# A change to a kernel

A Trainium2 kernel in raw Bass. Each change is traced through the code before it is run; then its result is given, and at the end why.

## The inputs

From the reference program:

~~~python
D_MODEL = 1024
BATCH = 1
SEQ = 512
DEPTH = 1
DA_HEADS = 8
DA_HEAD_DIM = 64
DA_V_DIM = 2 * DA_HEAD_DIM
DA_QK_WIDTH = DA_HEADS * 2 * DA_HEAD_DIM
DA_V_WIDTH = DA_HEADS * DA_V_DIM
DA_Q_BLOCK = 128
SSD_D_INNER = 2 * D_MODEL
SSD_HEAD_DIM = 64
SSD_HEADS = SSD_D_INNER // SSD_HEAD_DIM
SSD_GROUPS = 4
SSD_HEADS_PER_GROUP = SSD_HEADS // SSD_GROUPS
SSD_D_STATE = 128
SSD_BC_WIDTH = SSD_GROUPS * SSD_D_STATE
SSD_XBC_WIDTH = SSD_D_INNER + 2 * SSD_BC_WIDTH
SSD_CONV = 4
SSD_CHUNK = 256
DT_MIN = 0.001
DT_MAX = 0.1
N_BRANCHES = 2
IN_SPLITS = (DA_QK_WIDTH, DA_QK_WIDTH, DA_V_WIDTH, SSD_D_INNER, SSD_XBC_WIDTH, SSD_HEADS, N_BRANCHES * D_MODEL)
IN_WIDTH = sum(IN_SPLITS)
PEER_N_KEYS = 128
PEER_N_EXPERTS = PEER_N_KEYS * PEER_N_KEYS
PEER_HEADS = 8
PEER_TOPK = 16
PEER_QUERY_DIM = 256
PEER_HALF_DIM = PEER_QUERY_DIM // 2
PEER_TOKEN_BLOCK = 512
ALPHA = (2 * DEPTH) ** 0.25
BETA = (8 * DEPTH) ** -0.25
EPS = 1e-5
DEPTH_2 = 2
CHUNK = 64
N_MIXERS = 2
NEG = -1e30
def setup_inputs(seed=0):
    out = dict(first_inputs(seed))
    for name, value in second_inputs(seed + 1).items():
        if name != "x":
            out[name + "_2"] = value
    return out
def setup_inputs(seed=0):
    import zlib
    import numpy as np
    out = dict(_drawn_inputs(seed))
    spreads = {}
    factors = {'b_ada': 5.397,
     'conv_b': 8.0,
     'd_skip': 8.0,
     'ssd_norm_w': 6.539,
     'lambda_q1': 5.484,
     'lambda_k1': 8.0,
     'lambda_q2': 8.0,
     'lambda_k2': 8.0,
     'da_subln_w': 7.525,
     'rw_w2_2': 8.0,
     'rw_a0_2': 8.0,
     'rw_k_k_2': 8.0,
     'rw_k_a_2': 8.0,
     'rw_gn_w_2': 8.0,
     'rw_gn_b_2': 23.952,
     'ml_conv_b_2': 8.0,
     'ml_b_i_2': 64.0,
     'ml_hn_w_2': 8.0}
    for name, (base, spread) in spreads.items():
        noise = np.random.default_rng([zlib.crc32(name.encode()), seed]).standard_normal(out[name].shape)
        drawn = base * np.exp(spread * noise) if base else spread * noise
        out[name] = jnp.asarray(drawn.astype(out[name].dtype))
    for name, factor in factors.items():
        out[name] = (out[name] * factor).astype(out[name].dtype)
    return out
~~~

## The kernel

This version passes the check below. Parts that the changes do not touch are left out, as marked.

~~~python
from contextlib import ExitStack
import numpy as np
import concourse.bass as bass
from concourse import mybir
ALU = mybir.AluOpType
ACT = mybir.ActivationFunctionType
AX_X = mybir.AxisListType.X
F32 = mybir.dt.float32
F32R = mybir.dt.float32r
I32 = mybir.dt.int32
U32 = mybir.dt.uint32
P = 128
S = 512
D = 1024
KT = D // P
TB = S // P
# ... lines 17 to 22 left out
SSD_TILES = 16
SSD_GROUPS = 4
SSD_HEADS = 32
# ... lines 26 to 39 left out
def ds(start, n):
    return bass.ds(start, n)
class Chain:
    def __init__(self, eng, sem):
        self.eng, self.sem, self.n = eng, sem, 0
    def restart(self):
        self.eng.sem_clear(self.sem)
        self.n = 0
# ... lines 48 to 53 left out
        self.nc, self.name, self.sems, self.ctx = nc, name, [], ExitStack()
# ... lines 55 to 57 left out
    def sb(self, name, shape, dt=F32):
        return self.ctx.enter_context(self.nc.sbuf_tensor(f"{self.name}_{name}", shape, dt))
    def ps(self, name, shape, dt=F32):
        return self.ctx.enter_context(self.nc.psum_tensor(f"{self.name}_{name}", shape, dt))
    def sem(self, name):
        s = self.ctx.enter_context(self.nc.semaphore(f"{self.name}_{name}"))
        self.sems.append(s)
        return s
# ... lines 66 to 74 left out
        last = nc.tensor.matmul(out, w[:, k], x[:, k], start=(k == 0), stop=(k == n - 1))
# ... lines 76 to 80 left out
        last = nc.tensor.matmul(out, w[1][:, k], x[0][:, k], start=False, stop=(k == n - 1))
# ... lines 82 to 88 left out
        vec_loaded, x_loaded, made, chain_s, v_s = (ph.sem(n) for n in ("vec_loaded", "x_loaded", "made", "chain", "vchain"))
        act_s, silu_done, stepped, summed, biased = (ph.sem(n) for n in (
            "act", "silu_done", "stepped", "summed", "biased"))
# ... lines 92 to 94 left out
        acc, direct = ph.ps("acc", [P, 512]), ph.ps("direct", [P, 512])
# ... lines 96 to 215 left out
        ins = nc.vector.scalar_tensor_tensor(out=acc if k < KT - 1 else part, in0=w[:, k], scalar=csil[:, k:k + 1],
                                             in1=acc, op0=ALU.mult, op1=ALU.add)
# ... lines 218 to 223 left out
        last = nc.tensor.matmul(out[:, n:n + 1], part[:, n * P:(n + 1) * P], C.ones[:, 0:1], start=True, stop=True)
    return last
PIECES = 24
# ... lines 227 to 235 left out
    at = 48 * layer
# ... lines 237 to 241 left out
    for tb in range(TB):
        ins = nc.tensor.matmul(out[:, tb:tb + 1], sq[:, tb * P:(tb + 1) * P], C.ones[:, 0:1], start=(first and tb == 0),
                               stop=(last and tb == TB - 1))
# ... lines 245 to 251 left out
    for tb in range(TB):
        at = slice(tb * P, (tb + 1) * P)
        ins = nc.tensor.matmul(out[:, at], row[:, at], C.ident[:], start=True, stop=True)
# ... lines 255 to 258 left out
        ins = nc.vector.scalar_tensor_tensor(out=x, in0=u[:, n:n + S], scalar=taps(n, col), in1=x,
                                             op0=ALU.mult, op1=ALU.add)
# ... lines 261 to 266 left out
        self.index = {(name, j): n for n, (name, j, _) in enumerate(order)}
# ... lines 268 to 287 left out
    first = sum(counts[:i])
# ... lines 289 to 345 left out
def branches_phase(nc, io, C, late):
    R = Rounds(branch_rounds())
    W = branch_tiles()
    BANKS, SLOTS = 7, 2
# ... lines 350 to 364 left out
        chain_s = ph.sem("chain")
        xh, xl = ph.sb("xh", [P, KT, S], F32R), ph.sb("xl", [P, KT, S], F32R)
        wf = ph.sb("wf", [P, 2, KT, P])
        wh, wl = ph.sb("wh", [P, SLOTS, KT, P], F32R), ph.sb("wl", [P, SLOTS, KT, P], F32R)
# ... lines 369 to 372 left out
        rows = ph.sb("rows", [P, 4, S])
# ... lines 374 to 386 left out
        logits = ph.sb("logits", [P, 2, S])
# ... lines 388 to 390 left out
        ea, at = flat[:, 0:20 * P], flat[:, 20 * P:30 * P]
        t0, t1, dt, cum, one = (yo[0:32, 0], yo[0:32, 1], yo[0:32, 2], yo[0:32, 3], sqb[0:32])
# ... lines 393 to 672 left out
                def exps(p, qb):
                    act.wait_ge(max_ready, 4 * p + qb + 1)
                    for j in range(2):
                        u_n = 2 * qb + j
                        nc.scalar.activation(probs(qb)[:, j], probs(qb)[:, j], ACT.Exp, bias=nb[:, u_n:u_n + 1],
                                             scale=SCALE, accum_out=sums[:, u_n:u_n + 1]).then_inc(soft, 1)
# ... lines 679 to 933 left out
    for sb in range(TB):
        last = nc.vector.tensor_scalar(e[:, cb_slice(sb)], rows[:, sb * P:S], col(sb), 0.0, ALU.subtract, ALU.min)
# ... lines 936 to 939 left out
def mix_phase(nc, io, C, late):
    W = MIX_TILES
    T = len(W)
    BANKS, SLOTS, STAGE, RING, PARTS, LAG = 5, 2, 4, 3, 4, 3
    SOURCES = KT + SSD_TILES
# ... lines 945 to 951 left out
    with Phase(nc, "mix") as ph:
# ... lines 953 to 961 left out
        xh, xl = ph.sb("xh", [P, SOURCES, S], F32R), ph.sb("xl", [P, SOURCES, S], F32R)
        wf = ph.sb("wf", [P, 2, KT, P])
        wh, wl = ph.sb("wh", [P, SLOTS, KT, P], F32R), ph.sb("wl", [P, SLOTS, KT, P], F32R)
# ... lines 965 to 976 left out
        with ph.block() as block:
# ... lines 978 to 1094 left out
            def _(dve):
# ... lines 1096 to 1108 left out
                def take(t):
                    kind, i, half = W[t]
# ... lines 1111 to 1160 left out
def split_residual_phase(nc, C, name, weights, layer, part, src):
    SLOTS = 2
    with Phase(nc, name) as ph:
# ... lines 1164 to 1166 left out
        xh, xl = ph.sb("xh", [P, KT, S], F32R), ph.sb("xl", [P, KT, S], F32R)
        wf = [out_weights(C, r) for r in range(SLOTS)]
        wh, wl = ph.sb("wh", [P, SLOTS, KT, P], F32R), ph.sb("wl", [P, SLOTS, KT, P], F32R)
        sq, total = ph.sb("sq", [P, 2, S]), ph.sb("total", [P, S])
        acc = ph.ps("acc", [P, SLOTS, S])
# ... lines 1172 to 1244 left out
def first_block(nc, io, C):
    setup_phase(nc, io, C)
    with nc.semaphore("branches_done") as late:
# ... lines 1248 to 1250 left out
HEADS_PEER, TOPK = 8, 16
def top16(nc, link, values, work, best, index):
    link(nc.vector.max(best[:, 0:8], values))
    link(nc.vector.match_replace(work, best[:, 0:8], values, -1e30))
# ... lines 1255 to 1268 stand in the diff
        return None, t - 2 * HEADS_PEER
    return (2 * i + m, None) if m < QUERY_TILES else (None, HEAD_EXPERTS * i + m - QUERY_TILES)
# ... lines 1271 to 1278 stand in the diff
        loaded = [ph.sem(f"loaded{r}") for r in range(2)]
        act_stored = [ph.sem(f"act_stored{r}") for r in range(2)]
        gates_stored = [ph.sem(f"gates_stored{r}") for r in range(2)]
        act_loaded = [ph.sem(f"act_loaded{r}") for r in range(A_RING)]
# ... lines 1283 to 1286 left out
        (x_high, x_low, w_high, w_low, projected, evicted, scored, score_kept, selected, exp_in, exp_out, turned,
         sel_kept, rows_ready, crossed, gates_kept, weighted, wt_high, wt_low) = (ph.sem(n) for n in names)
        piece_loaded = [ph.sem(f"piece_loaded{r}") for r in range(2)]
        stepped, columns_s = ph.sem("stepped"), ph.sem("columns")
        (centered, squared, summed, rooted, scaled, grown, y_done, x_new, averaged, recentered, resquared, resummed,
         rerooted, final, finished, added, totalled) = (ph.sem(n) for n in (
# ... lines 1293 to 1308 stand in the diff
        index = ph.sb("index", [P, TB, 2, TOPK], U32)
        index_f = ph.sb("index_f", [P, TB, 2, TOPK])
        pwork = ph.sb("pwork", [P, TOPK * TOPK])
        top, soft = ph.sb("top", [P, TB, TOPK]), ph.sb("soft", [P, TB, TOPK])
        where = ph.sb("where", [P, TB, TOPK], U32)
        rank = ph.sb("rank", [P, 2, TB, TOPK], U32)
# ... lines 1315 to 1331 stand in the diff
            if c < 8:
                return parts[:, c]
# ... lines 1334 to 1345 stand in the diff
                sp.dma_start(keys[:], io["keys"]).then_inc(keys_loaded, 16)
# ... lines 1347 to 1355 left out
                def store_act(t):
                    e = peer_tile(t)[1]
                    if e is not None:
                        sp.wait_ge(evicted, t + 1 + BANKS)
                        sp.dma_start(io["acts"][e], aout[:, e % 2]).then_inc(act_stored[e % 2], 16)
                def store_gates(b):
                    sp.wait_ge(gates_kept, (b + 1) * (GATE_BLOCK // GROUP) + 2)
                    sp.dma_start(io["gates"][b], gout[:, b % 2]).then_inc(gates_stored[b % 2], 16)
# ... lines 1364 to 1382 left out
                for t in range(SCORE_TILES, SCORE_TILES + LAG):
# ... lines 1384 to 1386 left out
                    if t == SCORE_TILES + 1:
                        for r in range(2):
                            sp.wait_ge(gates_stored[r], 16 * (BLOCKS // 2))
                        for e in range(A_RING - 1):
                            load_weights(e)
                for e in range(P):
                    if e + A_RING - 1 < P:
# ... lines 1394 to 1411 stand in the diff
                act.sem_inc(score_kept, 1)
                act.sem_inc(gates_kept, 2)
                def w_highs(t):
# ... lines 1415 to 1417 left out
                    nc.scalar.activation(wh[:, t % SLOTS], wf[:, t % 2], ACT.Copy).then_inc(w_high, 1)
                def evict(t):
                    query, e = peer_tile(t)
                    act.wait_ge(projected, t + 1)
# ... lines 1422 to 1440 stand in the diff
                def keep_gates(n):
                    b, m = divmod(n, GATE_BLOCK // GROUP)
                    act.wait_ge(crossed, n + 1 + 2)
                    if m == 0 and b >= 2:
                        act.wait_ge(gates_stored[b % 2], 16 * (b // 2))
                    nc.scalar.activation(gout[:, b % 2].rearrange("p i t -> p t i")[:, GROUP * m:GROUP * m + GROUP],
                                         cross[:, n % 2], ACT.Copy).then_inc(gates_kept, 1)
# ... lines 1448 to 1454 left out
                nc.scalar.activation(deviation, banks[:, 7], ACT.Sqrt, scale=1.0 / D, bias=C.eps_ln[:]).then_inc(rooted, 1)
                w_highs(1)
                for k in range(KT):
# ... lines 1458 to 1463 stand in the diff
                        act.wait_ge(projected, SCORE_TILES + e - 1)
                    nc.scalar.activation(twh[:, e % 2], wts[:, e % 2], ACT.Copy).then_inc(wt_high, 1)
                for t in range(SCORE_TILES + 1):
                    if t == SCORE_TILES:
                        weight_high(0)
                    if t + 3 < SCORE_TILES + 2:
                        w_highs(t + 3)
# ... lines 1471 to 1484 stand in the diff
                for e in range(P):
                    if e:
# ... lines 1487 to 1492 stand in the diff
                        act.wait_ge(resummed, k - 3)
                    nc.scalar.activation(sq[:, k % 4], C.X[:, k], ACT.Square).then_inc(resquared, 1)
                act.wait_ge(resummed, KT)
                nc.scalar.activation(deviation, banks[:, 3], ACT.Sqrt, scale=1.0 / D, bias=C.eps_ln[:]).then_inc(rerooted, 1)
                for k in range(KT):
# ... lines 1498 to 1500 left out
                    nc.scalar.activation(sq[:, k % 4] if k else sq_total, C.X[:, k], ACT.Square, bias=C.v("ln2_b", k)
                                         ).then_inc(finished, 1)
# ... lines 1503 to 1524 stand in the diff
                                                            start=True, stop=True)
                                last.then_inc(scored, 1)
                def cross_group(n, slot):
                    pe.wait_ge(rows_ready, n + 1)
                    pe.wait_ge(gates_kept, n + 1)
                    for r in range(GROUP):
                        last = nc.tensor.matmul(cross[:, slot, r], second[:, GROUP * slot + r],
                                                first[:, GROUP * slot + r], start=True, stop=True)
                    last.then_inc(crossed, 1)
                def add_values(e, slot, begin=False, end=False):
# ... lines 1535 to 1546 stand in the diff
                        last.then_inc(projected, 1)
# ... lines 1548 to 1552 left out
                for k in range(KT):
                    pe.wait_ge(squared, k + 1)
# ... lines 1555 to 1570 stand in the diff
                    for m in range(SLOTS):
                        score_tile(SLOTS * i + (GATE_AT + m), m)
                        for n in range(2):
                            cross_group(2 * SLOTS * i + (2 * m + n), n)
# ... lines 1575 to 1581 stand in the diff
                with pe.Fori(1, P // SLOTS - 1) as i:
                    for m in range(SLOTS):
# ... lines 1584 to 1589 stand in the diff
                last.then_inc(averaged, 1)
                pe.wait_ge(stepped, 12 * KT)
# ... lines 1592 to 1605 left out
            def _(dve):
                link = Chain(dve, chain_s)
                def low(k):
# ... lines 1609 to 1630 left out
                for k in range(KT):
                    dve.wait_ge(grown, k + 1)
                    nc.vector.tensor_scalar(C.X[:, k], C.X[:, k], ln[:, 3, k:k + 1], None, ALU.add).then_inc(grown, 1)
# ... lines 1634 to 1652 stand in the diff
                    nc.vector.tensor_tensor(soft[:], top[:], top[:, :, 0:1].broadcast_to([P, TB, TOPK]), ALU.subtract
                                            ).then_inc(exp_in, 1)
                    at = ds(i * TOPK, TOPK)
                    for j in range(2):
                        link(nc.vector.tensor_tensor(pairs, rank_f[:, j].unsqueeze(3).broadcast_to(grid),
                                                     C.iota[:, 0:TOPK].unsqueeze(1).unsqueeze(1).broadcast_to(grid),
                                                     ALU.is_equal))
# ... lines 1660 to 1683 stand in the diff
                    if e >= 2:
                        dve.wait_ge(wt_low, e - 1)
                    split = "p (b t) -> p b t"
                    nc.vector.tensor_tensor(wts[:, e % 2].rearrange(split, t=GATE_BLOCK),
                                            ain[:, e % A_RING].rearrange(split, t=GATE_BLOCK),
                                            gin[e // 4 % 2][:, :, e % 4], ALU.mult).then_inc(weighted, 1)
                weights(0)
                for e in range(P):
                    if e + 1 < P:
                        weights(e + 1)
# ... lines 1694 to 1699 stand in the diff
                        if k % 4 == 0:
                            dve.wait_ge(piece_loaded[n % 2], 16 * (n // 2 + 1))
                        if k:
                            dve.wait_ge(stepped, KT * c + k)
                        ada_step(nc, part_of(c), part_of(c), C.H[:, 4 * (n % 2) + k % 4], C.csil[:, 8:16], k
# ... lines 1705 to 1712 stand in the diff
                dve.wait_ge(averaged, 1)
# ... lines 1714 to 1732 left out
                nc.vector.tensor_copy(C.ssq[:], banks[:, 5, 0:TB])
FF_TILES = 22
# ... lines 1735 to 1742 stand in the diff
def swiglu_phase(nc, io, C, layer):
    with Phase(nc, f"ff{layer}") as ph:
        BANKS, SLOTS = 4, 2
# ... lines 1746 to 1751 left out
        stepped, columns_s, chain_s = (ph.sem(n) for n in ("stepped", "columns", "chain"))
        hid_h, hid_l = ph.sb("hid_h", [P, FF_TILES, S], F32R), ph.sb("hid_l", [P, FF_TILES, S], F32R)
        xh, xl = ph.sb("xh", [P, KT, S], F32R), ph.sb("xl", [P, KT, S], F32R)
        wf = ph.sb("wf", [P, SLOTS, KT, P])
        wh, wl = ph.sb("wh", [P, SLOTS, KT, P], F32R), ph.sb("wl", [P, SLOTS, KT, P], F32R)
# ... lines 1757 to 1759 left out
        acc = ph.ps("acc", [P, BANKS, S])
        asum, mods = ph.ps("asum", [P, 2, ADA_CHUNK]), ph.ps("mods", [P, 48])
        spare = ph.ps("spare", [P, S])
        row, sq, total, tmp = prod[:, 0], act_sb, prod[:, 0], C.H
        ssum = spare[:, 0:TB]
        def pieces(at):
            n = PIECES * (at - 2) // 18
            end = PIECES * (at - 1) // 18
# ... lines 1768 to 1770 left out
        def source(u):
# ... lines 1772 to 1774 left out
            first, count = DOWN_PARTS[n]
# ... lines 1776 to 1963 left out
def rwkv_project_phase(nc, io, C, rkv, wl, al, gl, gl2):
    TILES, SLOTS, BANKS, STAGE, RING = 24, 2, 4, 4, 12
# ... lines 1966 to 1974 left out
        wh, wt = ph.sb("wh", [P, SLOTS, KT, P], F32R), ph.sb("wt", [P, SLOTS, KT, P], F32R)
        ws = ph.sb("ws", [P, KT, 288])
        stage = ph.sb("stage", [P, STAGE, S])
        xh, xl = ph.sb("xh", [P, RING, S], F32R), ph.sb("xl", [P, RING, S], F32R)
        acc = ph.ps("acc", [P, BANKS, S])
# ... lines 1980 to 1983 left out
        row, spread = rkv[:, 8], acc[:, BANKS - 1]
# ... lines 1985 to 2147 left out
def rwkv_heads_phase(nc, io, C, rkv, wl, al, gl, gl2):
    R = Rounds(rwkv_order())
    BANKS = 5
# ... lines 2151 to 2158 left out
        chain_s = ph.sem("chain")
# ... lines 2160 to 2499 left out
                    link(nc.vector.tensor_tensor_scan(buf("cum", j), C.carry[:], buf("sgw", j), 0.0, ALU.mult, ALU.add))
# ... lines 2501 to 2672 left out
def mlstm_phase(nc, io, C):
    R = Rounds(mlstm_rounds())
    W = mlstm_tiles()
    BANKS, SLOTS = 8, 2
# ... lines 2677 to 2679 left out
    with Phase(nc, "ml") as ph:
# ... lines 2681 to 2688 left out
        chain_s = ph.sem("chain")
        xh, xl = ph.sb("xh", [P, KT, S], F32R), ph.sb("xl", [P, KT, S], F32R)
        oh, ol = ph.sb("oh", [P, KT, S], F32R), ph.sb("ol", [P, KT, S], F32R)
        wf = ph.sb("wf", [P, 2, KT, P])
        wh, wl = ph.sb("wh", [P, SLOTS, KT, P], F32R), ph.sb("wl", [P, SLOTS, KT, P], F32R)
# ... lines 2694 to 2704 left out
        row, total, tmp = frow[:, 0], frow[:, 0], gate
# ... lines 2706 to 2708 left out
        li, fx, t, f, ng, m, one, em = (flat[0:8, n * S:(n + 1) * S] for n in range(8))
# ... lines 2710 to 2717 left out
        with ph.block() as block:
# ... lines 2719 to 2929 left out
                def exps(h):
                    act.wait_ge(shifted, h + 1)
                    nc.scalar.activation(e[:, buf(h)], e[:, buf(h)], ACT.Exp).then_inc(exp_done, 1)
# ... lines 2933 to 3010 left out
            def _(dve):
# ... lines 3012 to 3083 left out
                def low(kk):
# ... lines 3085 to 3155 left out
def final_phase(nc, io, C):
    with Phase(nc, "final") as ph:
# ... lines 3158 to 3160 left out
        row = ph.sb("row", [P, S])
# ... lines 3162 to 3186 left out
def second_block(nc, io, C):
    with ExitStack() as ctx:
        def sb(name, shape):
            return ctx.enter_context(nc.sbuf_tensor(name, shape, F32))
        rkv = sb("rkv", [P, 24, S])
        wl, al, gl, gl2 = sb("wl", [64, S]), sb("al", [64, S]), sb("gl", [P, S]), sb("gl2", [32, S])
# ... lines 3193 to 3199 left out
class Consts:
    def __init__(self, nc, ctx):
        def sb(name, shape, dt=F32):
            return ctx.enter_context(nc.sbuf_tensor(name, shape, dt))
        self.X, self.H = sb("X", [P, KT, S]), sb("H", [P, KT, S])
# ... lines 3205 to 3207 left out
        self.ones, self.ones_bd, self.ident = sb("ones", [P, P]), sb("ones_bd", [P, P]), sb("ident", [P, P])
# ... lines 3209 to 3211 left out
        self.iota = sb("iota", [P, P])
# ... lines 3213 to 3218 stand in the diff
        col = 48 * layer + 8 * part + k
# ... lines 3220 to 3222 left out
        C = Consts(nc, ctx)
        first_block(nc, io, C)
        second_block(nc, io, C)
def tiles(w, n=P):
    rows, cols = w.shape
# ... lines 3228 to 3230 left out
def layouts(i):
# ... lines 3232 to 3234 left out
    arrays = {
# ... lines 3236 to 3241 left out
        "w_out": tiles(i["w_out"][0]),
# ... lines 3243 to 3248 stand in the diff
        v = np.asarray(v).reshape(-1)
        return np.concatenate([v, np.zeros(P - v.size, v.dtype)])[:, None]
    conv, mlc = i["conv_w"][0], i["ml_conv_w_2"][0]
    parts = {
# ... lines 3253 to 3296 left out
    io = {k: nc.dram_tensor(f"in_{k}", a.shape, mybir.dt.from_np(a.dtype), kind="ExternalInput").ap()
          for k, a in arrays.items()}
    io["out"] = nc.dram_tensor("out_x", (P, KT, S), F32, kind="ExternalOutput").ap()
    for name, shape in SCRATCH.items():
        io[name] = nc.dram_tensor(name, shape, F32).ap()
# ... lines 3302 to 3305 left out
~~~

## The check

Each version is built for the chip and then run in the instruction-level simulator with its race detector on. The run must end, and the outputs must be finite and agree with the reference within bounds. A version can fail by a data race, a semaphore race, a deadlock, NaN or inf, wrong values, a read of memory that it has not written, or a refusal by the build. The simulator fills memory that was never written with NaN and refuses most reads of bytes that still belong to an earlier tile.

## Change 1, to the kernel above

~~~diff
--- before.py
+++ after.py
@@ -1255,14 +1255,38 @@
     link(nc.vector.max(best[:, 8:16], work))
     link(nc.vector.max_index(index[:, 0:8], best[:, 0:8], values))
     link(nc.vector.max_index(index[:, 8:16], best[:, 8:16], work))
-HEAD_TILES = 8
+HEAD_TILES = 10
 QUERY_TILES = 2
 HEAD_EXPERTS = HEAD_TILES - QUERY_TILES
 GATE_AT = HEADS_PEER * HEAD_TILES + 8
-GATE_TILES = 64
+GATE_TILES = 48
 SCORE_TILES = 144
 GATE_BLOCK = 32
 GROUP = 4
+DENSE = S - P
+DENSE_BLOCKS = DENSE // P
+SLOTS_TOKEN = HEADS_PEER * TOPK
+U_RING = V_RING = 4
+SIDE_DOTS = 8
+V_FROM = 17
+SIDE_SPLIT = 96
+def selection_dots(i):
+    return range(SIDE_DOTS * (i - 1), SIDE_DOTS * i) if i else range(0)
+GATE_DOTS = SIDE_DOTS * (HEADS_PEER - 1)
+VALUE_DOTS = GATE_DOTS + GATE_TILES + SCORE_TILES - GATE_AT - GATE_TILES
+def value_row_tile(j):
+    return V_FROM + j * (P - V_FROM - 1) // SLOTS_TOKEN
+def gathers_behind(t):
+    found = []
+    for j in range(SLOTS_TOKEN):
+        i, m = divmod(j, SIDE_DOTS)
+        at = HEAD_TILES * (i + 1) + m + (3 if m < U_RING else 5) if j < GATE_DOTS else j + 32
+        if at == t:
+            found.append(("u", j))
+    for j in range(SLOTS_TOKEN):
+        if SCORE_TILES + (value_row_tile(j - V_RING) + 4 if j >= V_RING else V_FROM - 1) == t:
+            found.append(("v", j))
+    return found
 def peer_tile(t):
     i, m = divmod(t, HEAD_TILES)
     if i >= HEADS_PEER:
@@ -1271,8 +1295,8 @@
 def peer_phase(nc, io, C):
     SLOTS, BANKS = 4, 2
     TILES = SCORE_TILES + P
-    GROUPS = S // GROUP
-    BLOCKS = S // GATE_BLOCK
+    GROUPS = DENSE // GROUP
+    BLOCKS = DENSE // GATE_BLOCK
     A_RING = 4
     with Phase(nc, "peer") as ph:
         keys_loaded = ph.sem("keys_loaded")
@@ -1293,16 +1317,19 @@
             "centered", "squared", "summed", "rooted", "scaled", "grown", "y_done", "x_new", "averaged", "recentered",
             "resquared", "resummed", "rerooted", "final", "finished", "added", "totalled"))
         ln = ph.sb("ln", [P, 4, KT])
-        chain_s = ph.sem("chain")
+        chain_s, tabled = ph.sem("chain"), ph.sem("tabled")
+        u_loaded, v_loaded = C.u_loaded, C.v_loaded
+        listed, side_made, side_turned, dotted, side_act, v_added, act_y, dve_y, y_turned = (ph.sem(n) for n in (
+            "listed", "side_made", "side_turned", "dotted", "side_act", "v_added", "act_y", "dve_y", "y_turned"))
         parts = ph.sb("parts", [P, 8, ADA_CHUNK])
         xh, xl = ph.sb("xh", [P, KT, S], F32R), ph.sb("xl", [P, KT, S], F32R)
         wf = ph.sb("wf", [P, 2, KT, P])
         wh, wl = ph.sb("wh", [P, SLOTS, KT, P], F32R), ph.sb("wl", [P, SLOTS, KT, P], F32R)
-        twh, twl = ph.sb("twh", [P, 2, S], F32R), ph.sb("twl", [P, 2, S], F32R)
-        aout = ph.sb("aout", [P, 2, S])
+        twh, twl = ph.sb("twh", [P, 2, DENSE], F32R), ph.sb("twl", [P, 2, DENSE], F32R)
+        aout = ph.sb("aout", [P, 2, DENSE])
         keys = ph.sb("keys", [P, 2, P])
         q = C.H[:, 0:2]
-        s = C.H[:, 2:4].rearrange("p j (b n) -> p j b n", n=P)
+        s = [C.H[:, n:n + 2].rearrange("p j (b n) -> p j b n", n=P) for n in (2, 6)]
         pairs = C.H[:, 4:6].rearrange("p j (b x y) -> p (j b) x y", x=TOPK, y=TOPK)
         work = ph.sb("work", [P, P])
         best = ph.sb("best", [P, TB, 2, TOPK])
@@ -1315,17 +1342,23 @@
         rank_f = ph.sb("rank_f", [P, 2, TB, TOPK])
         total = ph.sb("total", [P, TB])
         chosen = ph.sb("chosen", [P, TB, 3, HEADS_PEER * TOPK])
-        sel = ph.sb("sel", [P, 3, S])
+        sel = ph.sb("sel", [P, 2, DENSE])
         first, second = ph.sb("first", [P, 2 * GROUP, P]), ph.sb("second", [P, 2 * GROUP, P])
         gout = ph.sb("gout", [P, 2, P, GATE_BLOCK])
         words = gout[:].rearrange("p b i t -> p (b i t)")
-        gin = [words[:, 2048 * r:2048 * r + 2048].rearrange("p (b i t) -> p b i t", i=4, t=GATE_BLOCK)
+        gin = [words[:, 4 * DENSE * r:4 * DENSE * r + 4 * DENSE].rearrange("p (b i t) -> p b i t", i=4, t=GATE_BLOCK)
                for r in range(2)]
-        ain = words[:, 4096:4096 + A_RING * S].rearrange("p (r n) -> p r n", n=S)
-        wts = words[:, 6144:6144 + 2 * S].rearrange("p (r n) -> p r n", n=S)
+        ain = words[:, 8 * DENSE:8 * DENSE + A_RING * DENSE].rearrange("p (r n) -> p r n", n=DENSE)
+        wts = words[:, 12 * DENSE:12 * DENSE + 2 * DENSE].rearrange("p (r n) -> p r n", n=DENSE)
+        rows = ph.sb("rows", [P, 2, D])
+        side = rows[:, 0].rearrange("p (k n) -> p k n", n=P)
+        eid = ph.sb("eid", [P, SLOTS_TOKEN], U32)
+        araw, ag, wside = (ph.sb(n, [P, SLOTS_TOKEN]) for n in ("araw", "ag", "wside"))
+        u_rows, v_rows = io["u_rows"], io["v"].rearrange("a p d -> (a p) d")
         sq = words[:, 0:4 * S].rearrange("p (r n) -> p r n", n=S)
         deviation, inverse, sq_total = (words[:, n * S:(n + 1) * S] for n in (4, 5, 6))
         ORDER = (2, 3, 4, 5, 6, 7, 0, 1)
+        PAIRS_Y = (2, 3, 4, 5, 0, 1)
         banks = ph.ps("y", [P, KT, S])
         tables = (first, second)
         def part_of(c):
@@ -1334,12 +1367,21 @@
             c, h = divmod(c - 8, 2)
             return tables[c][:, 4 * h:4 * h + 4].rearrange("p a n -> p (a n)")
         def step_at(e):
-            n = e - 8
+            n = e - 24
             return n if 0 <= n < 12 * KT else None
         acc = banks[:, 0:2]
         sc = banks[:, 2:4].rearrange("p j (b n) -> p j b n", n=P)
         cross = banks[:, 4:6].rearrange("p j (b n) -> p j b n", n=P)
-        turn_banks = [sc[:, 0], sc[:, 1], banks[:, 6].rearrange("p (b n) -> p b n", n=P)]
+        turn_banks = [sc[:, 0], cross[:, 0], sc[:, 1]]
+        iota_p, gate_p = banks[:, 2, 0:P], banks[:, 3, 0:DENSE]
+        side_p = banks[:, 6:8].rearrange("p a n -> p (a n)")
+        y_sb = C.H[:]
+        def u_row(j):
+            r = j % U_RING
+            return parts[:, 2 * r:2 * r + 2].rearrange("p a n -> p (a n)")
+        def v_row(j):
+            r = j % V_RING
+            return rows[:, r] if r < 2 else words[:, 6144 + D * (r - 2):6144 + D * (r - 1)]
         with ph.block() as block:
             @block.sync
             def _(sp):
@@ -1394,18 +1436,41 @@
                         load_weights(e + A_RING - 1)
                     if e + SLOTS < P:
                         load(SCORE_TILES + e + SLOTS)
-                    if e % 4 == 1 and (e - 5) // 4 in range(PIECES):
-                        n = (e - 5) // 4
+                    if e % 4 == 1 and (e - 21) // 4 in range(PIECES):
+                        n = (e - 21) // 4
                         if n >= 2:
                             sp.wait_ge(stepped, 4 * (n - 1))
                         sp.dma_start(C.H[:, 4 * (n % 2):4 * (n % 2) + 4], ada_piece(io, 1, n)
                                      ).then_inc(piece_loaded[n % 2], 16)
             @block.gpsimd
             def _(pool):
+                def gather_u(j):
+                    pool.wait_ge(listed, j // TOPK + 1)
+                    if j >= U_RING:
+                        pool.wait_ge(dotted, j - U_RING + 1)
+                    nc.gpsimd.indirect_dma_start(out=u_row(j), out_offset=None, in_=u_rows,
+                                                 in_offset=bass.IndirectOffsetOnAxis(ap=eid[:, j:j + 1], axis=0)
+                                                 ).then_inc(u_loaded[j % U_RING], 16)
+                def gather_v(j):
+                    if j == 0:
+                        pool.wait_ge(side_turned, 1)
+                    if j == 2:
+                        for r in range(2):
+                            pool.wait_ge(gates_stored[r], 16 * (BLOCKS // 2))
+                    if j >= V_RING:
+                        pool.wait_ge(v_added, j - V_RING + 1)
+                    nc.gpsimd.indirect_dma_start(out=v_row(j), out_offset=None, in_=v_rows,
+                                                 in_offset=bass.IndirectOffsetOnAxis(ap=eid[:, j:j + 1], axis=0)
+                                                 ).then_inc(v_loaded[j % V_RING], 16)
                 for t in range(TILES):
                     pool.wait_ge(w_high, t + 1)
                     nc.gpsimd.tensor_tensor(wl[:, t % SLOTS], wf[:, t % 2], wh[:, t % SLOTS], ALU.subtract
                                             ).then_inc(w_low, 1)
+                    for kind, j in gathers_behind(t):
+                        if kind == "u":
+                            gather_u(j)
+                        else:
+                            gather_v(j)
             @block.scalar
             def _(act):
                 act.sem_inc(evicted, BANKS)
@@ -1422,19 +1487,20 @@
                     if e is None:
                         if query < 2:
                             act.wait_ge(x_low, KT)
+                            act.wait_ge(side_made, KT)
                         else:
                             act.wait_ge(scored, 2 * (query // 2))
                         nc.scalar.activation(q[:, query % 2], acc[:, t % BANKS], ACT.Copy).then_inc(evicted, 1)
                     else:
                         if e >= 2:
                             act.wait_ge(act_stored[e % 2], 16 * (e // 2))
-                        nc.scalar.activation(aout[:, e % 2], acc[:, t % BANKS], ACT.Gelu).then_inc(evicted, 1)
+                        nc.scalar.activation(aout[:, e % 2], acc[:, t % BANKS, 0:DENSE], ACT.Gelu).then_inc(evicted, 1)
                 def keep_scores(i):
-                    if i:
-                        act.wait_ge(selected, i)
+                    if i >= 2:
+                        act.wait_ge(selected, i - 1)
                     for j in range(2):
                         act.wait_ge(scored, 2 * i + j + 1)
-                        nc.scalar.activation(s[:, j], sc[:, j], ACT.Copy).then_inc(score_kept, 1)
+                        nc.scalar.activation(s[i % 2][:, j], sc[:, j], ACT.Copy).then_inc(score_kept, 1)
                 def exps(i):
                     act.wait_ge(exp_in, i + 1)
                     nc.scalar.activation(soft[:], soft[:], ACT.Exp).then_inc(exp_out, 1)
@@ -1458,6 +1524,12 @@
                     act.wait_ge(scaled, k + 1)
                     nc.scalar.activation(xh[:, k], C.H[:, k], ACT.Identity, bias=ln[:, 1, k:k + 1]).then_inc(x_high, 1)
                 w_highs(2)
+                for k in range(KT):
+                    nc.scalar.activation(side[:, k], C.H[:, k, DENSE:S], ACT.Identity, bias=ln[:, 1, k:k + 1]
+                                         ).then_inc(side_made, 1)
+                def side_gelu(a, b):
+                    act.wait_ge(dotted, b)
+                    nc.scalar.activation(ag[:, a:b], araw[:, a:b], ACT.Gelu).then_inc(side_act, 1)
                 def weight_high(e):
                     act.wait_ge(weighted, e + 1)
                     if e >= 2:
@@ -1471,14 +1543,15 @@
                     if t >= 1:
                         evict(t - 1)
                     i, m = divmod(t, HEAD_TILES)
-                    if m == 2 and 1 <= i <= HEADS_PEER:
-                        exps(i - 1)
                     if m == 4 and i < HEADS_PEER:
                         keep_scores(i)
+                    if m == 5 and 1 <= i <= HEADS_PEER:
+                        exps(i - 1)
                     if t == GATE_AT:
-                        for n in range(3):
+                        for n in range(2):
                             act.wait_ge(turned, n + 1)
-                            nc.scalar.activation(sel[:, n], turn_banks[n], ACT.Copy).then_inc(sel_kept, 1)
+                            nc.scalar.activation(sel[:, n], turn_banks[n][:, 0:DENSE_BLOCKS], ACT.Copy
+                                                 ).then_inc(sel_kept, 1)
                     if GATE_AT < t <= GATE_AT + GATE_TILES:
                         for n in range(2):
                             keep_gates(2 * (t - 1 - GATE_AT) + n)
@@ -1487,6 +1560,14 @@
                         weight_high(e)
                     if e + 2 < P:
                         w_highs(SCORE_TILES + e + 2)
+                    if e == 1:
+                        side_gelu(0, SIDE_SPLIT)
+                    if e == 20:
+                        side_gelu(SIDE_SPLIT, SLOTS_TOKEN)
+                act.wait_ge(stepped, 12 * KT)
+                for n in range(0, len(PAIRS_Y), 2):
+                    act.wait_ge(y_done, n + 1)
+                    nc.scalar.activation(y_sb[:, PAIRS_Y[n]], banks[:, PAIRS_Y[n]], ACT.Copy).then_inc(act_y, 1)
                 for k in range(KT):
                     act.wait_ge(recentered, k + 1)
                     if k >= 4:
@@ -1503,22 +1584,23 @@
                     nc.scalar.activation(C.X[:, k], C.X[:, k], ACT.Identity, bias=C.v("ln2_b", k))
             @block.tensor
             def _(pe):
-                def score_tile(t, slot, fresh=False):
+                def score_tile(t, slot, fresh=False, n=DENSE):
                     pe.wait_ge(w_low, t + 1)
                     pe.wait_ge(evicted, t + 1)
-                    out = acc[:, slot % BANKS]
+                    out = acc[:, slot % BANKS, 0:n]
                     for k in range(KT):
                         if fresh:
                             pe.wait_ge(x_low, k + 1)
-                        nc.tensor.matmul(out, wh[:, slot, k], xh[:, k], start=(k == 0), stop=False)
-                        nc.tensor.matmul(out, wh[:, slot, k], xl[:, k], start=False, stop=False)
-                        last = nc.tensor.matmul(out, wl[:, slot, k], xh[:, k], start=False, stop=(k == KT - 1))
+                        nc.tensor.matmul(out, wh[:, slot, k], xh[:, k, 0:n], start=(k == 0), stop=False)
+                        nc.tensor.matmul(out, wh[:, slot, k], xl[:, k, 0:n], start=False, stop=False)
+                        last = nc.tensor.matmul(out, wl[:, slot, k], xh[:, k, 0:n], start=False, stop=(k == KT - 1))
                     last.then_inc(projected, 1)
-                def head(i, fresh=False):
-                    for m in range(HEAD_TILES):
-                        score_tile(i * HEAD_TILES + m, m % SLOTS, fresh and m == 0)
+                def heads(i, fresh=False):
+                    for n in range(2 * HEAD_TILES):
+                        h, m = divmod(n, HEAD_TILES)
+                        score_tile(i * (2 * HEAD_TILES) + n, n % SLOTS, fresh and n == 0, S if m < QUERY_TILES else DENSE)
                         if m == 3:
-                            pe.wait_ge(score_kept, 2 * i + 1)
+                            pe.wait_ge(score_kept, 4 * i + (2 * h + 1))
                             for j in range(2):
                                 for tb in range(TB):
                                     last = nc.tensor.matmul(sc[:, j, tb], q[:, j, tb * P:(tb + 1) * P], keys[:, j],
@@ -1535,12 +1617,15 @@
                     pe.wait_ge(w_low, e + (SCORE_TILES + 1))
                     pe.wait_ge(wt_low, e + 1)
                     r = slot % 2
-                    for k in ORDER:
-                        if begin and k == 0:
+                    for b in PAIRS_Y:
+                        if begin and b == 0:
                             pe.wait_ge(evicted, SCORE_TILES + BANKS)
-                        nc.tensor.matmul(banks[:, k], wh[:, slot, k], twh[:, r], start=begin, stop=False)
-                        nc.tensor.matmul(banks[:, k], wh[:, slot, k], twl[:, r], start=False, stop=False)
-                        last = nc.tensor.matmul(banks[:, k], wl[:, slot, k], twh[:, r], start=False, stop=end)
+                        tb, half = divmod(b, 2)
+                        high, low = (x[:, r, tb * P:(tb + 1) * P] for x in (twh, twl))
+                        v_high, v_low = (x[:, slot, 4 * half:4 * half + 4].rearrange("p k n -> p (k n)") for x in (wh, wl))
+                        nc.tensor.matmul(banks[:, b], high, v_high, start=begin, stop=False)
+                        nc.tensor.matmul(banks[:, b], low, v_high, start=False, stop=False)
+                        last = nc.tensor.matmul(banks[:, b], high, v_low, start=False, stop=end)
                         if end:
                             last.then_inc(y_done, 1)
                     if not end:
@@ -1555,16 +1640,20 @@
                     nc.tensor.matmul(banks[:, 7], C.ones[:], sq[:, k % 4], start=(k == 0), stop=(k == KT - 1)
                                      ).then_inc(summed, 1)
                 pe.wait_ge(keys_loaded, 16)
-                head(0, True)
-                with pe.Fori(1, HEADS_PEER) as i:
-                    head(i)
+                heads(0, True)
+                pe.wait_ge(side_made, KT)
+                for k in range(KT):
+                    last = nc.tensor.transpose(side_p[:, k * P:(k + 1) * P], side[:, k], C.ident[:])
+                last.then_inc(side_turned, 1)
+                with pe.Fori(1, HEADS_PEER // 2) as i:
+                    heads(i)
                 with pe.Fori(0, (GATE_AT - HEADS_PEER * HEAD_TILES) // SLOTS) as i:
                     for m in range(SLOTS):
                         score_tile(SLOTS * i + (HEADS_PEER * HEAD_TILES + m), m)
                 pe.wait_ge(selected, HEADS_PEER)
                 pe.wait_ge(score_kept, 2 * HEADS_PEER + 1)
                 for n in range(3):
-                    for tb in range(TB):
+                    for tb in range(DENSE_BLOCKS):
                         last = nc.tensor.transpose(turn_banks[n][:, tb], chosen[:, tb, n], C.ident[:])
                     last.then_inc(turned, 1)
                 with pe.Fori(0, GATE_TILES // SLOTS) as i:
@@ -1575,7 +1664,7 @@
                 with pe.Fori(0, (SCORE_TILES - GATE_AT - GATE_TILES) // SLOTS) as i:
                     for m in range(SLOTS):
                         score_tile(SLOTS * i + (GATE_AT + GATE_TILES + m), m)
-                pe.wait_ge(sel_kept, 3)
+                pe.wait_ge(sel_kept, 2)
                 pe.wait_ge(gates_kept, GROUPS + 2)
                 for m in range(SLOTS):
                     add_values(m, m, begin=(m == 0))
@@ -1584,6 +1673,13 @@
                         add_values(SLOTS * i + m, m)
                 for m in range(SLOTS):
                     add_values(P - SLOTS + m, m, end=(m == SLOTS - 1))
+                pe.wait_ge(act_y, len(PAIRS_Y) // 2)
+                pe.wait_ge(dve_y, TB * 2 - len(PAIRS_Y) // 2)
+                for k in ORDER:
+                    for tb in range(TB):
+                        half, at = 2 * tb + k // 4, k % 4 * P
+                        last = nc.tensor.transpose(banks[:, k, tb * P:(tb + 1) * P], y_sb[:, half, at:at + P], C.ident[:])
+                    last.then_inc(y_turned, 1)
                 for n, k in enumerate(ORDER):
                     pe.wait_ge(x_new, n + 1)
                     last = nc.tensor.matmul(banks[:, 2], C.ones[:], C.X[:, k], start=(n == 0), stop=(n == KT - 1))
@@ -1634,19 +1730,31 @@
                 dve.wait_ge(grown, 2 * KT)
                 dve.sem_inc(crossed, 2)
                 dve.wait_ge(x_low, KT)
+                dve.wait_ge(side_made, KT)
                 grid = [P, TB, TOPK, TOPK]
-                with dve.Fori(0, HEADS_PEER) as i:
+                def dot(j):
+                    if j == 0:
+                        dve.wait_ge(side_turned, 1)
+                    dve.wait_ge(u_loaded[j % U_RING], 16 * (j // U_RING + 1))
+                    nc.vector.scalar_tensor_tensor(out=u_row(j), in0=u_row(j), scalar=1.0, in1=side_p, op0=ALU.mult,
+                                                   op1=ALU.mult, accum_out=araw[:, j:j + 1]).then_inc(dotted, 1)
+                for i in range(HEADS_PEER):
                     link.restart()
+                    dots = iter(selection_dots(i))
                     for j in range(2):
                         dve.wait_ge(score_kept, 2 * i + j + 2)
                         link(nc.vector.memset(work[:, 0:1], 0.0))
                         for tb in range(TB):
-                            top16(nc, link, s[:, j, tb], work[:], best[:, tb, j], index[:, tb, j])
+                            top16(nc, link, s[i % 2][:, j, tb], work[:], best[:, tb, j], index[:, tb, j])
+                            if i and tb % 2:
+                                dot(next(dots))
                     link(nc.vector.tensor_copy(index_f[:], index[:]))
                     link(nc.vector.tensor_tensor(pairs, best[:, :, 0].unsqueeze(3).broadcast_to(grid),
                                                  best[:, :, 1].unsqueeze(2).broadcast_to(grid), ALU.add))
                     for tb in range(TB):
                         top16(nc, link, pairs[:, tb].rearrange("p a b -> p (a b)"), pwork[:], top[:, tb], where[:, tb])
+                        if i:
+                            dot(next(dots))
                     link(nc.vector.tensor_scalar(rank[:, 0], where[:], 4, None, ALU.logical_shift_right))
                     link(nc.vector.tensor_scalar(rank[:, 1], where[:], 15, None, ALU.bitwise_and))
                     link(nc.vector.tensor_copy(rank_f[:], rank[:]))
@@ -1660,24 +1768,49 @@
                         link(nc.vector.tensor_tensor(pairs, pairs,
                                                      index_f[:, :, j].unsqueeze(2).broadcast_to(grid), ALU.mult))
                         link(nc.vector.reduce_sum(chosen[:, :, j, at], pairs, AX_X))
+                    nc.vector.scalar_tensor_tensor(out=eid[:, at], in0=chosen[:, TB - 1, 0, at], scalar=float(P),
+                                                   in1=chosen[:, TB - 1, 1, at], op0=ALU.mult, op1=ALU.add
+                                                   ).then_inc(listed, 1)
                     dve.wait_ge(exp_out, i + 1)
                     link(nc.vector.reduce_sum(total[:], soft[:], AX_X))
                     link(nc.vector.reciprocal(total[:], total[:]))
                     nc.vector.tensor_tensor(chosen[:, :, 2, at], soft[:],
                                             total[:].unsqueeze(2).broadcast_to([P, TB, TOPK]), ALU.mult
                                             ).then_inc(selected, 1)
-                dve.wait_ge(sel_kept, 3)
-                with dve.Fori(0, GROUPS // 2) as i:
-                    for b in range(2):
-                        dve.wait_ge(crossed, 2 * i + b + 1)
-                        for r in range(GROUP):
-                            n = b * GROUP + r
-                            t = i * (2 * GROUP) + n
-                            nc.vector.tensor_scalar(first[:, n], C.iota[:], sel[:, 0, ds(t, 1)],
-                                                    sel[:, 2, ds(t, 1)], ALU.is_equal, ALU.mult)
-                            last = nc.vector.tensor_scalar(second[:, n], C.iota[:], sel[:, 1, ds(t, 1)],
-                                                           None, ALU.is_equal)
-                        last.then_inc(rows_ready, 1)
+                link.restart()
+                dve.wait_ge(turned, 3)
+                dve.wait_ge(sel_kept, 2)
+                link(nc.vector.tensor_copy(iota_p, C.iota[:]))
+                wide = [P, GROUP, P]
+                for n in range(GROUPS):
+                    b = n % 2
+                    one = slice(GROUP * b, GROUP * b + GROUP)
+                    t = slice(GROUP * n, GROUP * n + GROUP)
+                    dve.wait_ge(crossed, n + 1)
+                    row = iota_p.unsqueeze(1).broadcast_to(wide)
+                    nc.vector.tensor_tensor(first[:, one], row, sel[:, 0, t].unsqueeze(2).broadcast_to(wide), ALU.is_equal
+                                            ).then_inc(tabled, 1)
+                    nc.vector.tensor_tensor(second[:, one], row, sel[:, 1, t].unsqueeze(2).broadcast_to(wide), ALU.is_equal)
+                    dve.wait_ge(tabled, n + 1)
+                    nc.vector.tensor_tensor(first[:, one], first[:, one], gate_p[:, t].unsqueeze(2).broadcast_to(wide),
+                                            ALU.mult).then_inc(rows_ready, 1)
+                    if b:
+                        dot(GATE_DOTS + n // 2)
+                for j in range(GATE_DOTS + GATE_TILES, VALUE_DOTS):
+                    dot(j)
+                def side_weights(a, b, n):
+                    dve.wait_ge(side_act, n)
+                    link(nc.vector.tensor_tensor(wside[:, a:b], ag[:, a:b], chosen[:, TB - 1, 2, a:b], ALU.mult))
+                def add_row(j):
+                    dve.wait_ge(v_loaded[j % V_RING], 16 * (j // V_RING + 1))
+                    if j == 0:
+                        dve.wait_ge(dotted, SLOTS_TOKEN)
+                        ins = nc.vector.tensor_scalar(side_p, v_row(j), wside[:, j:j + 1], None, ALU.mult)
+                    else:
+                        dve.wait_ge(v_added, j)
+                        ins = nc.vector.scalar_tensor_tensor(out=side_p, in0=v_row(j), scalar=wside[:, j:j + 1], in1=side_p,
+                                                             op0=ALU.mult, op1=ALU.add)
+                    ins.then_inc(v_added, 1)
                 def weights(e):
                     dve.wait_ge(act_loaded[e % A_RING], 16 * (e // A_RING + 1))
                     dve.wait_ge(gate_loaded[e // 4 % 2], 16 * (e // 8 + 1))
@@ -1694,6 +1827,15 @@
                     dve.wait_ge(wt_high, e + 1)
                     nc.vector.tensor_tensor(twl[:, e % 2], wts[:, e % 2], twh[:, e % 2], ALU.subtract
                                             ).then_inc(wt_low, 1)
+                    if VALUE_DOTS + e < SLOTS_TOKEN:
+                        dot(VALUE_DOTS + e)
+                    if e == V_FROM - 1:
+                        side_weights(0, SIDE_SPLIT, 1)
+                    if e == 24:
+                        side_weights(SIDE_SPLIT, SLOTS_TOKEN, 2)
+                    for j in range(SLOTS_TOKEN):
+                        if value_row_tile(j) == e:
+                            add_row(j)
                     if step_at(e) is not None:
                         c, k = divmod(step_at(e), KT)
                         n = 2 * c + k // 4
@@ -1705,8 +1847,15 @@
                                  ).then_inc(stepped, 1)
                 dve.wait_ge(wt_low, P)
                 link.restart()
+                dve.wait_ge(stepped, 12 * KT)
+                dve.wait_ge(v_added, SLOTS_TOKEN)
+                for b in range(2 * DENSE_BLOCKS, 2 * TB):
+                    nc.vector.tensor_copy(y_sb[:, b], banks[:, b]).then_inc(dve_y, 1)
+                for n in range(1, len(PAIRS_Y), 2):
+                    dve.wait_ge(y_done, n + 1)
+                    nc.vector.tensor_copy(y_sb[:, PAIRS_Y[n]], banks[:, PAIRS_Y[n]]).then_inc(dve_y, 1)
                 for n, k in enumerate(ORDER):
-                    dve.wait_ge(y_done, n + 1)
+                    dve.wait_ge(y_turned, n + 1)
                     nc.vector.scalar_tensor_tensor(out=C.X[:, k], in0=banks[:, k], scalar=C.m(0, 5, k), in1=C.X[:, k],
                                                    op0=ALU.mult, op1=ALU.add).then_inc(x_new, 1)
                 dve.wait_ge(x_new, KT)
@@ -1735,8 +1884,8 @@
 CHUNK = 64
 CHUNKS = S // CHUNK
 DECAY = -float(np.exp(-0.5))
-SCRATCH = {"logits": (2 * KT, P, S), "cum": (SSD_HEADS, S), "branches": (KT + SSD_TILES, P, S), "stabilisers": (2, 8, S), "gates": (S // 32, P, P, 32),
-           "acts": (P, P, S)}
+SCRATCH = {"logits": (2 * KT, P, S), "cum": (SSD_HEADS, S), "branches": (KT + SSD_TILES, P, S), "stabilisers": (2, 8, S), "gates": ((S - P) // 32, P, P, 32),
+           "acts": (P, P, S - P)}
 UP_TILES = 2 * FF_TILES
 DOWN_PARTS = [(0, 8), (8, 8), (16, 6)]
 FF_UNITS = UP_TILES + len(DOWN_PARTS) * KT
@@ -3213,6 +3362,8 @@
         self.ssq, self.eps_rms = sb("ssq", [P, TB]), sb("eps_rms", [P, 1])
         self.eps_ln = sb("eps_ln", [P, 1])
         self.nslope, self.nlam, self.subln = sb("nslope", [P, 8]), sb("nlam", [P, 1]), sb("subln", [P, 1])
+        self.u_loaded = [ctx.enter_context(nc.semaphore(f"u_loaded{r}")) for r in range(U_RING)]
+        self.v_loaded = [ctx.enter_context(nc.semaphore(f"v_loaded{r}")) for r in range(V_RING)]
     def v(self, name, k=0, n=1):
         return self.vec[:, ds(VEC_AT[name] + k, n)]
     def m(self, layer, part, k):
@@ -3243,6 +3394,7 @@
         "w_query": tiles(i["peer_w_query"][0]),
         "keys": i["peer_sub_keys"][0].transpose(2, 0, 1),
         "u": i["peer_u"][0].reshape(P, P, KT, P).transpose(0, 3, 2, 1),
+        "u_rows": i["peer_u"][0],
         "v": i["peer_v"][0].reshape(P, P, D),
     }
     def pad(v):
~~~

### Trace

1. The diff, hunk by hunk.
 - Constants: `HEAD_TILES` 8→10, `GATE_TILES` 64→48, `DENSE`=384, the side constants and gather schedule.
 - `GROUPS` becomes 96 and `BLOCKS` 12.
 - Buffers: `twh/twl/aout/sel` shrink. `s` becomes two buffers, C.H[2:4] and [6:8]. New: `rows`, `eid`, `araw`, `ag`, `wside`. `words` is re-cut. PSUM bank 2 is `iota_p`, 3 is `gate_p`, 6:8 is `side_p`; `turn_banks` use banks 2, 4, 3.
 - SP: ada pieces start at e=21 instead of 5.
 - Pool: gathers into `parts` (u) and `rows`/`words` (v).
 - ACT: side copy, `keep_scores` one head further ahead, `exps` at m=5, two `sel` copies, side Gelu, y evictions.
 - PE: heads two at a time, side transposes, y token-major in banks 0..5, transposes back.
 - DVE: unrolled heads with dots, wide gate tables, side weights, `add_row`, y copies.
 - `SCRATCH`, semaphores in `Consts`, input `u_rows`.

2. Tile counts. The heads take 80 tiles and `GATE_AT`=88; gates cover 88..135 and 8 tiles remain to 144. Experts: 8·8=64, then `t - 16` for t=80..143 gives 64..127, so 128 in all. `heads(i)` runs 20 tiles, a multiple of SLOTS=4, so slot n%4 equals t%4. The PE score wait `4 * i + (2 * h + 1)` is 2·head+1, matching the initial credit 1. At m=3 the tile waited `evicted, t + 1` with credit 2, so tile m=1 is evicted and q is ready. Closed.

3. Double-buffered `s`. `keep_scores(i)` waits `selected, i - 1` for i>=2, so head i-2 is finished with `s[i % 2]`. q, s0, pairs and s1 take C.H 0:2, 2:4, 4:6 and 6:8, disjoint. Their first writers follow `x_low, KT` and `side_made, KT`. Closed.

4. Can the first dots deadlock? Dot 0 waits `side_turned`, which PE gives after tile 19. Gather 4 stands behind t=19 and waits `dotted` 1. Pool issues w_low for tile 19 before that gather, so PE finishes tile 19. Its eviction wait needs tile 17, at ACT t=18, and the `w_highs(21)` there needs loads up to w_low of tile 19. ACT stops earlier only in `exps(0)` at t=15, which needs head 0, without dots. `exps(1)` at t=25 needs dots 0..7, whose last gather is behind t=22, fed by `w_highs(22)` at ACT t=19. `listed` 1 is given before DVE waits for `exp_out`. No cycle.

5. Middle and last heads. Gather 12 is behind t=29 and waits `dotted` 9, dot 8 in head 2, whose scores are kept at ACT t=24. For head 7, gather 52 is behind 79 and waits dot 48; scores are kept at t=74. Gather 55 is behind 82, before `exps(7)` at t=85. The pattern holds.

6. Gate stage. Gather 56+k is behind tile 88+k and waits `dotted` 53+k, so dot 52+k. DVE runs dot 56+k after group 2k+1. ACT at t=89+k waits for groups 2k and 2k+1, hence for dot 55+k, whose gather is behind 87+k; w_high has reached 91+k. The 48 dots are 56..103; 104..111 follow with gathers 136..143; then `dot(VALUE_DOTS + e)`, e=0..15, gives 112..127 with gathers 144..159. `w_highs(SCORE_TILES + e)` runs at ACT e-2. Closed.

7. PSUM in that stage. ACT copies banks 2 and 4 before `sel_kept` reaches 2; DVE waits for that and `turned` 3 before writing bank 2, and only reads bank 3. PE writes bank 4 again after `rows_ready` 1, itself behind `sel_kept` 2. `add_values` starts bank 2 after `gates_kept, GROUPS + 2`=98, which implies every `rows_ready`, so DVE has finished banks 2 and 3. No collision.

8. Wide tables. Each `tensor_tensor` has one PSUM input at most: `row`, then `gate_p`. The product waits `tabled, n + 1`. The `second` write precedes the instruction that raises `rows_ready` on the same strict FIFO queue, and the Trainium skill's VectorE page has the next operation start after the pipe drains when held. Might PE see an unfinished `second`? The product waits for `first`, is issued behind `second`, and completes behind it in that in-order pipe. `crossed` has credit 2, so table half b is rewritten after group n-2. Closed.

9. Dots and rings. `u_row(j)` is two 512-word parts, 1024 words, four slots filling `parts`. Each slot has its own semaphore, and gather j waits dot j-4, so no two DMAs share a count in flight. The dot has one PSUM input (`side_p`). Last dot at e=15; ada first writes `parts` at e=24. `eid` = 128·first+second, at most 16383, exact in fp32; Pool reads it after `listed, j // TOPK + 1`. The u and v row orders agree with it.

10. `words`, in words. gin is 0..3072, ain 3072..4608, wts 4608..5376, v slots 6144..8192, the exact size of `gout`. Gather 2 waits both `gates_stored` at 96, which is 6 stores each. `rows[:, 0]` held `side`, and gather 0 waits `side_turned`. Final layer-norm buffers end at 3584, off the v slots.

11. Value rows. `value_row_tile` runs 17..126. Gather j is behind e=tile(j-4)+4, at most tile(j)+1 because four rows span at least three tiles. That needs `w_highs` at ACT tile(j)-1, which needs DVE `weights(tile(j))` issued at DVE e=tile(j)-1. Its projected wait is for value tile(j)-3. The last gather is behind 144+126=270, below 272. The gather's `v_added` wait is for DVE work at e'=tile(j-4), whose own gather is behind e'+1 at most. No cycle. Gelu 0..95 at ACT e=1 and 96..127 at e=20 precede DVE e=16 and e=24; row 96 is used at e=99. `add_row(0)` overwrites `side_p` after `dotted` 128; later rows wait `v_added, j`.

12. Ada shift. Pieces at e=21+4n, steps from 24, ending at 119: 96 steps. Piece n waits `stepped` 4(n-1), met at DVE e=19+4n, whose row needs Pool 20+4n, loaded at SP 16+4n. Fine.

13. Output. Bank 2tb+half holds tokens tb by 512 features; the stationary slice is 128 wide and the moving one 512. Banks 6 and 7 match `side_p`. ACT copies 2, 4, 0 (3 counts) and DVE 6, 7, 3, 5, 1 (5), as PE waits. Both wait `stepped, 12 * KT` before writing C.H. The transposes use half=2tb+k//4 and column k%4·128, right for feature block k. DVE reads after `y_turned`; PE reuses bank 2 after `x_new` 1.

14. Space. `rows` adds 8 KiB and the small ones 2 KiB; twh/twl, aout and sel return 2, 1 and 3 KiB. Net growth is 4 KiB; some constants are left out, so the total cannot be formed. `store_gates` calls and the gate loads are also left out. `Chain.__call__` is unprinted.

15. Weighing. No fault was found. The riskiest new access is the u gather into `parts` under the dots, with its deadlock risk at tile 19; `pool.wait_ge(dotted, j - U_RING + 1)` placed after that tile's `w_low` closes it. What remains is the unseen space total and the builder's rules for the indirect DMA. The forecast is a pass.

Verdict before the run: it passes the check (chance of passing: 79 in 100).

### Result

The version passed the check. It also gave the right result on a Trainium2 chip.

## Why change 1 passed

A near version failed with a data race:

~~~text
RaceCondition: Single-core race (core 0)
WRITE(peer_y) without proper synchronization with prior op READ(peer_y) which is DVE instruction #2112, but this WRITE is only synchronized with DVE instructions through #2109.
[cut]
~~~

From that version to this one:

~~~diff
--- before.py
+++ after.py
@@ -1269,5 +1269,5 @@
 U_RING = V_RING = 4
 SIDE_DOTS = 8
-V_FROM = 4
+V_FROM = 17
 SIDE_SPLIT = 96
 def selection_dots(i):
@@ -1285,5 +1285,5 @@
             found.append(("u", j))
     for j in range(SLOTS_TOKEN):
-        if SCORE_TILES + (value_row_tile(j - V_RING) + 4 if j >= V_RING else 2) == t:
+        if SCORE_TILES + (value_row_tile(j - V_RING) + 4 if j >= V_RING else V_FROM - 1) == t:
             found.append(("v", j))
     return found
@@ -1319,6 +1319,5 @@
         ln = ph.sb("ln", [P, 4, KT])
         chain_s, tabled = ph.sem("chain"), ph.sem("tabled")
-        u_loaded = [ph.sem(f"u_loaded{r}") for r in range(U_RING)]
-        v_loaded = [ph.sem(f"v_loaded{r}") for r in range(V_RING)]
+        u_loaded, v_loaded = C.u_loaded, C.v_loaded
         listed, side_made, side_turned, dotted, side_act, v_added, act_y, dve_y, y_turned = (ph.sem(n) for n in (
             "listed", "side_made", "side_turned", "dotted", "side_act", "v_added", "act_y", "dve_y", "y_turned"))
@@ -1806,4 +1805,5 @@
                     dve.wait_ge(v_loaded[j % V_RING], 16 * (j // V_RING + 1))
                     if j == 0:
+                        dve.wait_ge(dotted, SLOTS_TOKEN)
                         ins = nc.vector.tensor_scalar(side_p, v_row(j), wside[:, j:j + 1], None, ALU.mult)
                     else:
@@ -3363,4 +3363,6 @@
         self.eps_ln = sb("eps_ln", [P, 1])
         self.nslope, self.nlam, self.subln = sb("nslope", [P, 8]), sb("nlam", [P, 1]), sb("subln", [P, 1])
+        self.u_loaded = [ctx.enter_context(nc.semaphore(f"u_loaded{r}")) for r in range(U_RING)]
+        self.v_loaded = [ctx.enter_context(nc.semaphore(f"v_loaded{r}")) for r in range(V_RING)]
     def v(self, name, k=0, n=1):
         return self.vec[:, ds(VEC_AT[name] + k, n)]
~~~

The weakest place is `side_p`, PSUM banks 6 and 7. Every `dot` reads it as the normalised side tokens, then `add_row(0)` overwrites it as the value accumulator.

Two lines keep this right. `V_FROM = 17` puts `add_row(0)` at e = 17. `VALUE_DOTS` is 56 + 48 + 144 − 88 − 48 = 112, so `dot(VALUE_DOTS + e)` issues dot 127 at e = 15. Then `dve.wait_ge(dotted, SLOTS_TOKEN)` makes the write wait for the completion of all 128 readers. Later rows chain on `v_added`.

The near version had `V_FROM = 4` and no such wait. Its `add_row(0)` came at e = 4, directly after `dot(116)`. The message reports a WRITE to `peer_y` against the READ of DVE #2112, ordered only through #2109. It does not name the writer; the pair is likely `add_row(0)` and `dot(116)`.

The early start held a second fault, not run: dots 117 to 127 would have read the overwritten bank. With the wait alone at e = 4, DVE would have stood before those dots for ever, so the wait needs the later start. No run shows that the later start needs the wait: at e = 17 `weights(18)` has already waited for `wt_low` 17, an increment by an instruction issued after dot 127.

The deciding rule comes from the message: program order alone between two VectorE instructions does not count as synchronisation. The Trainium skill's VectorE page says that the DRAIN does not make a same-engine read-after-write safe, with measurements; it does not speak of a write after a read, as here.

The trace in hindsight. The forecast was right. Step 11 decided it with "`add_row(0)` overwrites `side_p` after `dotted` 128", together with step 9's last dot at e=15.
Step 6 is false in "w_high has reached 91+k": at t = 89+k, `w_highs(t + 3)` stands before `keep_gates`, so it is 92+k.
Step 11 is false in "needs DVE `weights(tile(j))` issued at DVE e=tile(j)-1": at ACT e = tile(j)-1, `weight_high(e)` needs `weights(tile(j)-1)`, issued at DVE e = tile(j)-2. Both slips leave more room.
Steps 4, 5, 6, 11 and 12 rested partly on left-out waits of `w_highs` and the loads. The pass settles step 14's space total and the indirect DMA's build rules.

To carry over. When a PSUM operand read by a series of VectorE instructions is reused as an accumulator, check that the last reader is issued before the first overwrite and that the overwrite is ordered after the completion of all the readers (here by the wait on their full completion count), even on the same engine.
